# A change to a kernel

A Trainium2 kernel in Tile. Each change is traced through the code before it is run; then its result is given, and at the end why.

## The inputs

From the reference program:

~~~python
D_MODEL = 1024
BATCH = 1
SEQ = 1024
DEPTH = 2
DEC_BATCH = 8
DEC_SEQ = 8
PAST_LEN = 8192
PAGE_SIZE = 128
N_MIXERS = 2
N_CONV_LAYERS = (DEPTH + 1) // 2
N_SSM_LAYERS = DEPTH // 2
CONV_WIDTH = 31
GROUP_SIZE = 16
N_GROUPS = D_MODEL // GROUP_SIZE
STATE_DIM = 64
D_FF = int(math.ceil(8 * D_MODEL / 3 / 256)) * 256
EPS = 1e-6
DT_MIN = 1e-3
DT_MAX = 1e-1
kernel_name = "hybrid_conformer_conv_s5_decoder_step"
~~~

The reference program's inputs, by name, type and shape:

~~~text
x_prompt: float32 [1, 1024, 1024]
x_sample: float32 [8, 8, 1024]
cache_conv: float32 [1, 8, 30, 1024]
state_ssm_re: float32 [1, 8, 64, 64]
state_ssm_im: float32 [1, 8, 64, 64]
norm_mix: float32 [2, 1024]
norm_ffn: float32 [2, 1024]
norm_final: float32 [1024]
conv_w_pw1: float32 [1, 1024, 2048]
conv_b_pw1: float32 [1, 2048]
conv_w_dw: float32 [1, 31, 1024]
conv_b_dw: float32 [1, 1024]
conv_ln_g: float32 [1, 1024]
conv_ln_b: float32 [1, 1024]
conv_w_pw2: float32 [1, 1024, 1024]
ssm_lam_re: float32 [1, 64, 64]
ssm_lam_im: float32 [1, 64, 64]
ssm_log_dt: float32 [1, 64]
ssm_b_re: float32 [1, 64, 64, 16]
ssm_b_im: float32 [1, 64, 64, 16]
ssm_c_re: float32 [1, 64, 16, 64]
ssm_c_im: float32 [1, 64, 16, 64]
ssm_d: float32 [1, 1024]
ssm_w_glu: float32 [1, 1024, 2048]
ssm_b_glu: float32 [1, 2048]
ffn_w_gate: float32 [2, 1024, 2816]
ffn_w_up: float32 [2, 1024, 2816]
ffn_w_down: float32 [2, 2816, 1024]
~~~

## The kernel

This version passes the check below. Parts that the changes do not touch are left out, as marked.

~~~python
import math
from contextlib import ExitStack, contextmanager
import concourse.bass as bass
import concourse.tile as tile
from concourse import mybir
from concourse._compat import with_exitstack
F32 = mybir.dt.float32
F32R = mybir.dt.float32r
I32 = mybir.dt.int32
AF = mybir.ActivationFunctionType
ALU = mybir.AluOpType
P = 128
D = 1024
NFB = D // P
SEQ = 1024
NB, NS = 8, 8
L = 8
NCK = SEQ // L
NCOL = NB + NCK
NT = L * NCOL
DFF = 2816
NFF = DFF // P
W = 31
HIST = W - 1
WIN = HIST + NS
NM = 5
PADC = NM - 1
LAG = 2
G, C, PS = 64, 16, 64
GF = P // C
GU = GF // 2
NU = G // GU
NLV = 7
EPS = 1e-6
TB = 102
CH = ((0, 408), (408, 408), (816, 272))
K_GM0, K_GF0, K_GM1, K_GF1, K_GFIN = 0, 8, 16, 24, 32
K_B1V, K_B1G, K_BDW, K_LNG, K_LNB, K_BGV, K_BGG = 40, 48, 56, 64, 72, 80, 88
K_TAP = 96
K_DREP = K_TAP + NFB * W
K_GREP = K_DREP + G
K_MC = K_GREP + G
K_MJ = K_MC + C
K_SIG = K_MJ + L
K_KR, K_KI = K_SIG + 1, K_SIG + 2
K_ID = K_SIG + 4
K_RJ = K_ID + P
NK = K_RJ + P + L
@with_exitstack
def decoder_kernel(ctx: ExitStack, tc: tile.TileContext, A):
    nc = tc.nc
    V, S, PE, GP, SP = nc.vector, nc.scalar, nc.tensor, nc.gpsimd, nc.sync
    cpool = ctx.enter_context(tc.tile_pool(name="cpool", bufs=1))
    spool = ctx.enter_context(tc.tile_pool(name="spool", bufs=2))
    wpool = ctx.enter_context(tc.tile_pool(name="wpool", bufs=3))
    bpool = ctx.enter_context(tc.tile_pool(name="bpool", bufs=32))
    psum = ctx.enter_context(tc.tile_pool(name="psum", bufs=6, space=bass.MemoryType.PSUM))
    paux = ctx.enter_context(tc.tile_pool(name="paux", bufs=2, space=bass.MemoryType.PSUM))
    dram = ctx.enter_context(tc.tile_pool(name="dram", bufs=1, space=bass.MemoryType.DRAM))
    cst = cpool.tile([P, NK], F32, name="cst")
    ident = cst[:, K_ID : K_ID + P]
    ones = cpool.tile([P, P], F32, name="ones")
    GP.memset(ones, 1.0)
    def big(name, dt=F32):
        return bpool.tile([P, NT], dt, tag="big", name=name)
    def claim(t):
        GP.memset(t[:, :1], 0.0)
    @contextmanager
    def later(n):
        at = tc.cur_priority
        tc.cur_priority = at + n
        yield
        tc.cur_priority = at
    def col(k, i=0):
        return cst[:, k + i : k + i + 1]
    def mm_bank(name):
        return psum.tile([P, 512], F32, tag="mm", name=name)
    def aux_bank(name):
        return paux.tile([P, 512], F32, tag="aux", name=name)
    def banks(name):
        return [mm_bank(f"{name}_{i}") for i in range(3)]
    def fetch_weight(src, name):
        w = wpool.tile([P, D], F32, tag="w", name=name, bufs=2)
        SP.dma_start(w, src)
        return w, name
    def split_weight(w, name):
        wh = wpool.tile([P, D], F32R, tag="wh", name=f"{name}h")
        S.activation(wh, w, AF.Copy)
        wl = wpool.tile([P, D], F32R, tag="wl", name=f"{name}l")
        V.tensor_sub(wl, w, wh.bitcast(F32))
        return wh, wl
    def load_weight(src, name):
        return split_weight(*fetch_weight(src, name))
    def product(ps, w, wcols, x, first, last, chunks=range(len(CH))):
        wh, wl = w[0][:, wcols], w[1][:, wcols]
        for i, (a, b) in enumerate(((wh, x[0]), (wh, x[1]), (wl, x[0]))):
            for c in chunks:
                o, n = CH[c]
                PE.matmul(ps[c][:, :n], a, b[:, o : o + n], start=first and i == 0, stop=last and i == 2)
    def kcols(k):
        return slice(k * P, (k + 1) * P)
    def split_scaled(x, gain, name):
        h = big(f"{name}h", F32R)
        S.activation(h, x, AF.Copy, scale=gain)
        lo = big(f"{name}l", F32R)
        V.scalar_tensor_tensor(lo, x, gain, h.bitcast(F32), op0=ALU.mult, op1=ALU.subtract)
        return h, lo
    def split(x, name):
        h = big(f"{name}h", F32R)
        S.activation(h, x, AF.Copy)
        lo = big(f"{name}l", F32R)
        V.tensor_sub(lo, x, h.bitcast(F32))
        return h, lo
    def blocks_of(o, n):
        return [(b, min(TB, o + n - b)) for b in range(o, o + n, TB)]
    def feature_sum(accs, o, n, scale, add, name):
        bl = blocks_of(o, n)
        ps = aux_bank(f"{name}ps")
        for c, (b, m) in enumerate(bl):
            for i, acc in enumerate(accs):
                PE.matmul(
                    ps[:m, c : c + 1], acc[:, b : b + m], ones[:, 0:1], start=i == 0, stop=i == len(accs) - 1
                )
        s = spool.tile([TB, len(bl)], F32, tag="st", name=f"{name}s", bufs=6)
        m = bl[-1][1]
        nf = len(bl) if m == TB else len(bl) - 1
        if m < TB:
            GP.memset(s, 1.0)
            V.tensor_scalar(s[:m, nf:], ps[:m, nf : nf + 1], scale, add, op0=ALU.mult, op1=ALU.add)
        V.tensor_scalar(s[:, :nf], ps[:TB, :nf], scale, add, op0=ALU.mult, op1=ALU.add)
        return s
    def inv_sqrt(s, name):
        sh = list(s.shape)
        q, t = [spool.tile(sh, F32, tag="st", name=f"{name}{i}", bufs=6) for i in "qt"]
        V.tensor_scalar(q.bitcast(I32), s.bitcast(I32), -0.5, float(0x5F3759DF), op0=ALU.mult, op1=ALU.add)
        for _ in range(3):
            V.tensor_mul(t, q, s)
            V.scalar_tensor_tensor(t, t, -0.5, q, op0=ALU.mult, op1=ALU.mult)
            V.scalar_tensor_tensor(q, t, 1.5, q, op0=ALU.add, op1=ALU.mult)
        return q
    def diagonal(q, o, n, name, pool=None):
        if pool is None:
            dg = big(f"{name}dg")
        else:
            dg = pool.tile([P, CH[0][1]], F32, tag="dg", name=f"{name}dg", bufs=2)
        bl = blocks_of(o, n)
        nf = len(bl) if bl[-1][1] == TB else len(bl) - 1
        V.tensor_mul(
            dg[:TB, : nf * TB].rearrange("p (c t) -> p c t", t=TB),
            ident[:TB, :TB].unsqueeze(1).to_broadcast([TB, nf, TB]),
            q[:, :nf].unsqueeze(2).to_broadcast([TB, nf, TB]),
        )
        if nf < len(bl):
            m = bl[-1][1]
            V.tensor_mul(dg[:TB, nf * TB : n], ident[:TB, :m], q[:, nf : nf + 1].to_broadcast([TB, m]))
        return dg
    def spread(q, out, o, n, name, pool=None, at=0):
        dg = diagonal(q, o, n, name, pool)
        for i, (co, cn) in enumerate(CH):
            if o <= co < o + n:
                ps = aux_bank(f"{name}p{i}")
                PE.matmul(ps[:, :cn], ones[:TB], dg[:TB, co - o : co - o + cn], start=True, stop=True)
                S.activation(out[:, co - at : co - at + cn], ps[:, :cn], AF.Copy)
    def spread_steps(q, ps, o, n, name):
        dg = diagonal(q, o, n, name)
        for j in range(o // NCOL, (o + n) // NCOL):
            PE.matmul(
                ps[:, :NCOL],
                cst[:TB, K_RJ + L - j : K_RJ + L - j + P],
                dg[:TB, j * NCOL - o : (j + 1) * NCOL - o],
                start=j == 0,
                stop=j == L - 1,
            )
    class SquareSum:
        def __init__(self, name, engines=(V,), piece=big):
            self.name, self.engines, self.piece, self.out, self.k = name, engines, piece, None, 0
            self.acc = [None] * len(engines)
        def add(self, x, fb, o=0, n=NT):
            c = slice(o, o + n)
            e = fb % len(self.engines)
            if self.acc[e] is None:
                self.acc[e] = big(f"{self.name}acc{e}")
            if fb == e:
                S.activation(self.acc[e][:, c], x[:, c], AF.Square)
            else:
                self.k += 1
                t = self.piece(f"{self.name}sq{self.k}")
                S.activation(t[:, :n], x[:, c], AF.Square)
                self.engines[e].tensor_add(self.acc[e][:, c], self.acc[e][:, c], t[:, :n])
        def inv(self, o, n):
            nm = f"{self.name}_{o}"
            return inv_sqrt(feature_sum(self.acc, o, n, 1.0 / D, EPS, nm), nm)
        def rstd(self, o=0, n=NT):
            if self.out is None:
                self.out = big(f"{self.name}b")
            spread(self.inv(o, n), self.out, o, n, f"{self.name}_{o}")
            return self.out
    xt = []
    SP.dma_start(cst, A["cst"])
    first_w = []
    for fb in range(NFB):
        t = big(f"x{fb}")
        SP.dma_start(t, A["xT"][fb * P : (fb + 1) * P])
        xt.append(t)
        if fb < 2:
            first_w.append(fetch_weight(A["pw1"][fb * NFB], f"p{'vg'[fb]}0"))
    xn = []
    for fb in range(NFB):
        xn.append(split_scaled(xt[fb], col(K_GM0, fb), f"c{fb}"))
        if fb < 2:
            first_w[fb] = split_weight(*first_w[fb])
    ss = SquareSum("r0")
    for fb in range(NFB):
        ss.add(xt[fb], fb)
    rs = ss.rstd()
    ssm = {}
    def ssm_parameters():
        cp = [P, G]
        n = [0]
        scratch = [[big(f"scr{i}"), 0] for i in range(3)]
        e, et = big("epow"), big("epowT")
        for t in [t for t, _ in scratch] + [e, et]:
            claim(t)
        def small(keep=False, w=1):
            if keep:
                n[0] += 1
                return cpool.tile(cp, F32, name=f"sk{n[0]}")
            place = next(p for p in scratch if p[1] + w <= NT // G)
            t, o = place
            place[1] = o + w
            return t[:, o * G : (o + w) * G]
# ... lines 232 to 258 left out
        V.tensor_scalar(q, q, magic, None, op0=ALU.subtract)
# ... lines 260 to 266 left out
        V.tensor_scalar(r, r, -pi, pi, op0=ALU.max, op1=ALU.min)
        m8 = small(True)
        V.tensor_mul(m8, mag, mag)
        V.tensor_mul(m8, m8, m8)
# ... lines 271 to 273 left out
        V.tensor_scalar(fh, fh, 768.0, None, op0=ALU.subtract)
# ... lines 275 to 277 left out
        zc = cpool.tile([P, NLV, G], F32, name="zc")
        zs = cpool.tile([P, NLV, G], F32, name="zs")
# ... lines 280 to 283 left out
        V.tensor_scalar(tq, tr, magic, None, op0=ALU.add)
        V.tensor_scalar(tq, tq, magic, None, op0=ALU.subtract)
# ... lines 286 to 289 left out
        V.tensor_scalar(tq, tr, magic, None, op0=ALU.add)
        V.tensor_scalar(tq, tq, magic, None, op0=ALU.subtract)
# ... lines 292 to 294 left out
        for y, x in ((tq, tr), (a, r)):
            V.tensor_scalar(y, x, -1.0, None, op0=ALU.mult)
            V.tensor_tensor(y, y, x, op=ALU.max)
            V.tensor_scalar(y, y, -1.0, math.pi / 2, op0=ALU.mult, op1=ALU.add)
        den, inv, t1 = small(), small(), small()
        V.tensor_mul(den, lr, lr)
        V.tensor_mul(t1, li, li)
        V.tensor_add(den, den, t1)
        V.reciprocal(inv, den)
        sn, cs = small(), small()
        S.activation(sn, r, AF.Sin)
        S.activation(cs, a, AF.Sin)
        S.activation(zsf, tr, AF.Sin)
        S.activation(zcf, tq, AF.Sin)
        V.tensor_scalar(zsf, zsf, col(K_SIG), None, op0=ALU.mult)
        ar, ai = small(), small()
        V.tensor_mul(ar, mag, cs)
        V.tensor_mul(ai, mag, sn)
        nr, cfr, cfi, t2 = small(), small(), small(), small()
        V.tensor_scalar(nr, ar, 1.0, None, op0=ALU.subtract)
        V.tensor_mul(den, den, inv)
        V.tensor_scalar(den, den, -1.0, 2.0, op0=ALU.mult, op1=ALU.add)
        V.tensor_mul(den, den, inv)
        V.tensor_mul(cfr, nr, lr)
        V.tensor_mul(t1, ai, li)
# ... lines 320 to 324 left out
        V.tensor_mul(cfi, cfi, den)
        kcr, kci = small(True), small(True)
        V.tensor_scalar(t1, cfi, col(K_KI), None, op0=ALU.mult)
        V.scalar_tensor_tensor(kcr, cfr, col(K_KR), t1, op0=ALU.mult, op1=ALU.add)
        V.tensor_scalar(t1, cfr, col(K_KI), None, op0=ALU.mult)
        V.scalar_tensor_tensor(kci, cfi, col(K_KR), t1, op0=ALU.mult, op1=ALU.subtract)
        def cmul(outr, outi, xr, xi):
            V.tensor_mul(t1, xr, ar)
            V.tensor_mul(t2, xi, ai)
            V.tensor_sub(outr, t1, t2)
            V.tensor_mul(t1, xr, ai)
            V.tensor_mul(t2, xi, ar)
            V.tensor_add(outi, t1, t2)
        Ar = cpool.tile([P, G, L + 1], F32, name="Ar")
        Ai = cpool.tile([P, G, L + 1], F32, name="Ai")
        V.tensor_copy(Ar[:, :, 0], col(K_KR).to_broadcast(cp))
        V.tensor_copy(Ai[:, :, 0], col(K_KI).to_broadcast(cp))
        for t in range(L):
            cmul(Ar[:, :, t + 1], Ai[:, :, t + 1], Ar[:, :, t], Ai[:, :, t])
        p8, q8 = small(True), small(True)
        V.tensor_copy(p8[:PS], Ar[:PS, :, L])
        V.tensor_copy(p8[PS:], Ai[PS:, :, L])
# ... lines 347 to 353 left out
        ed = dram.tile([2, C, L, G, P], F32, name="edup")
        ssm.update(Ar=Ar, Ai=Ai, m8=m8, zc=zc, zs=zs, kcr=kcr, kci=kci, p8=p8, q8=q8, e=e, et=et, ed=ed)
        for nm in ("v1", "w1", "tt", "tc", "ts"):
            ssm[nm] = [dram.tile([P, D], F32, name=f"st_{nm}{fb}") for fb in range(NFB)]
    def transpose_powers():
        e, et = ssm["e"], ssm["et"]
        for b in range(2):
            ps = aux_bank(f"et{b}")
            for j in range(4):
                jj = b * 4 + j
                PE.transpose(ps[:, j * P : (j + 1) * P], e[:, jj * P : (jj + 1) * P], ident)
            S.activation(et[:, b * 512 : (b + 1) * 512], ps, AF.Copy)
    def replicate_powers(c0, n):
        et, ed = ssm["et"], ssm["ed"]
        for c in range(c0, c0 + n):
            for r in range(2):
                SP.dma_start(
                    ed[r, c].rearrange("j g h -> g j h"),
                    et[r * G : (r + 1) * G, : L * P].rearrange("g (j h) -> g j h", h=P),
                )
    def ssm_tables(pool, u):
        fb, half = u // 2, u % 2
# ... lines 376 to 378 left out
        def buf():
            n[0] += 1
            return pool.tile([P, 576], F32, tag="b", name=f"b{u}_{n[0]}")
        def keep(t, kind):
            SP.dma_start(ssm[kind][fb][:, half * 512 : (half + 1) * 512], t[:, :512])
# ... lines 384 to 397 left out
        bc = pool.tile([P, 5, GU, C], F32, tag="bc", name=f"bc{u}", bufs=2)
# ... lines 399 to 406 left out
        w1 = buf()
        S.activation(w1[:, :512].rearrange("p (g c t) -> p g c t", c=C, t=L), wev[:, :, :, 1:], AF.Copy)
        keep(w1, "w1")
        x0, x1 = [pool.tile([P, GU, C], F32, tag="x0", name=f"x{u}_{i}", bufs=4) for i in range(2)]
# ... lines 411 to 416 left out
        S.activation(
            xr[:, :512].rearrange("p (g c j) -> p g c j", c=C, j=L),
            x0.unsqueeze(3).to_broadcast([P, GU, C, L]),
            AF.Copy,
        )
        ps = aux_bank(f"kr{u}")
        for g in range(GU):
            PE.matmul(ps[:, g * P : (g + 1) * P], xr[:, g * P : (g + 1) * P], wev[:, g, :, :L], start=True, stop=True)
        dd = pool.tile([P, GU, C], F32, tag="x0", name=f"dd{u}", bufs=4)
        V.tensor_mul(
# ... lines 427 to 434 left out
        tv = tt[:, :512].rearrange("p (gc i) -> p gc i", i=L)
        V.tensor_scalar(tv, kv, col(K_MJ, 0), None, op0=ALU.mult)
        for s in range(1, L):
            V.scalar_tensor_tensor(
                tv[:, :, s:], kv[:, :, : L - s], col(K_MJ, s), tv[:, :, s:], op0=ALU.mult, op1=ALU.add
            )
        keep(tt, "tt")
# ... lines 442 to 464 left out
    with tc.tile_pool(name="conv", bufs=2) as cv:
        def pointwise(fb):
            if fb == 0:
                wv, wg = first_w
            else:
                wv = load_weight(A["pw1"][fb], f"pv{fb}")
                wg = load_weight(A["pw1"][NFB + fb], f"pg{fb}")
            pv, pg = banks(f"pv{fb}"), banks(f"pg{fb}")
            if fb == 0:
                for k in range(NFB):
                    product(pv, wv, kcols(k), xn[k], k == 0, k == NFB - 1)
                    product(pg, wg, kcols(k), xn[k], k == 0, k == NFB - 1)
            else:
                for p, w in ((pv, wv), (pg, wg)):
                    for k in range(NFB):
                        product(p, w, kcols(k), xn[k], k == 0, k == NFB - 1)
            v, sg = big(f"v{fb}"), big(f"sg{fb}")
            for p, (o, n) in zip(pv, CH):
                V.tensor_mul(v[:, o : o + n], p[:, :n], rs[:, o : o + n])
            for p, (o, n) in zip(pg, CH):
                V.tensor_mul(sg[:, o : o + n], p[:, :n], rs[:, o : o + n])
            S.activation(sg, sg, AF.Sigmoid, bias=col(K_B1G, fb))
            V.scalar_tensor_tensor(v, v, col(K_B1V, fb), sg, op0=ALU.add, op1=ALU.mult)
            return v
        def toeplitz(wr, fb, q):
            shp = [P, 2 * NM, C, L]
            t = cv.tile(shp, F32, tag="tz", name=f"tz{fb}_{q}", bufs=3)
            (V if fb >= NFB - 2 and q % 2 else GP).tensor_mul(
                t,
                wr[:, q * 2 * NM : (q + 1) * 2 * NM].unsqueeze(2).to_broadcast(shp),
                cst[:, K_MC : K_MC + C].unsqueeze(1).unsqueeze(3).to_broadcast(shp),
            )
            return t
        def relayout(fb, v):
            f0 = slice(fb * P, (fb + 1) * P)
            vj = v.rearrange("p (j n) -> p j n", n=NCOL)
            vs = dram.tile([P, L, NCK], F32, name=f"vs{fb}")
            SP.dma_start(vs, vj[:, :, NB:])
            u = big(f"u{fb}")
            uv = u[:, : GF * (PADC + NCK)].rearrange("p (g n) -> p g n", g=GF)
            GP.memset(uv[:, :, :PADC], 0.0)
            SP.dma_start(uv[:, :, PADC:], vs.rearrange("(g c) j n -> (c j) g n", g=GF))
            tail = cv.tile([P, L, 4], F32, tag="tail", name=f"tail{fb}")
            V.tensor_copy(tail, vj[:, :, NCOL - 4 :])
            SP.dma_start(A["vtail"][f0], tail)
            win = cv.tile([P, NB, WIN], F32, tag="win", name=f"win{fb}")
            SP.dma_start(win, A["cache"][f0])
            V.tensor_copy(win[:, :, HIST:].rearrange("p b j -> p j b"), vj[:, :, :NB])
            SP.dma_start(A["vwin"][f0], win)
            y = big(f"y{fb}")
            ysm = y.rearrange("p (j n) -> p j n", n=NCOL)[:, :, :NB].rearrange("p j b -> p b j")
            V.tensor_scalar(ysm, win[:, :, 0:NS], col(K_TAP, fb * W), None, op0=ALU.mult)
            for k in range(1, W):
                V.scalar_tensor_tensor(
                    ysm, win[:, :, k : k + NS], col(K_TAP, fb * W + k), ysm, op0=ALU.mult, op1=ALU.add
                )
            wr = cv.tile([P, GF * NM, L], F32, tag="wr", name=f"wr{fb}")
            SP.dma_start(wr, A["wrep"][fb])
            return uv, wr, y
        def depthwise(fb, uv, wr, y):
            yu = big(f"yu{fb}")
            yuv = yu[:, : GF * NCK].rearrange("p (g n) -> p g n", g=GF)
            ys = dram.tile([P, L, NCK], F32, name=f"ys{fb}")
            for h in range(2):
                ps = aux_bank(f"dw{fb}_{h}")
                for g in range(GU):
                    if g % 2 == 0:
                        tz = toeplitz(wr, fb, h * 2 + g // 2)
                    for m in range(NM):
                        PE.matmul(
                            ps[:, g * P : (g + 1) * P],
                            tz[:, (g % 2) * NM + m].rearrange("p c i -> p (c i)"),
                            uv[:, h * GU + g, PADC - m : PADC - m + NCK],
                            start=m == 0,
                            stop=m == NM - 1,
                        )
                S.activation(yu[:, h * 512 : (h + 1) * 512], ps, AF.Copy)
                hp = slice(h * PS, (h + 1) * PS)
                SP.dma_start(
# ... lines 544 to 546 left out
        def moments(fb):
            bias = col(K_BDW, fb)
            if fb < NFB // 2:
                if fb == 0:
                    ln["s"] = big("lnsum")
                    V.tensor_scalar(ln["s"], yt[0], bias, None, op0=ALU.add)
                else:
                    V.scalar_tensor_tensor(ln["s"], yt[fb], bias, ln["s"], op0=ALU.add, op1=ALU.add)
                if fb < NFB // 2 - 1:
                    return
                ln["c"], ln["q"] = big("lnc"), big("lnsq")
                spread(feature_sum([ln["s"]], 0, NT, 2.0 / D, 0.0, "lc"), ln["c"], 0, NT, "lc")
                V.scalar_tensor_tensor(ln["s"], ln["c"], -float(NFB // 2), ln["s"], op0=ALU.mult, op1=ALU.add)
                for k in range(fb + 1):
# ... lines 561 to 566 left out
        def deviations(fb):
            V.scalar_tensor_tensor(yt[fb], yt[fb], col(K_BDW, fb), ln["c"], op0=ALU.add, op1=ALU.subtract)
            if fb == 0:
                S.activation(ln["q"], yt[fb], AF.Square)
            else:
                t = big(f"lnd{fb}")
                S.activation(t, yt[fb], AF.Square)
                V.tensor_add(ln["q"], ln["q"], t)
        staged, ln = [], {}
        silu = spool.tile([P, 1], F32, tag="silu", name="silu", bufs=1)
        GP.memset(silu, 0.0)
        for fb in range(NFB + LAG):
            if fb < NFB:
# ... lines 580 to 586 left out
    with tc.tile_pool(name="lnp", bufs=2) as lp:
        def chunk_tile(tag, name, bufs=2):
            return lp.tile([P, CH[0][1]], F32, tag=tag, name=name, bufs=bufs)
        scales = []
        for o, n in CH:
            y = yt[NFB - 1]
            c = slice(o, o + n)
            V.scalar_tensor_tensor(
                y[:, c], y[:, c], col(K_BDW, NFB - 1), ln["c"][:, c], op0=ALU.add, op1=ALU.subtract
            )
            V.tensor_add(ln["s"][:, c], ln["s"][:, c], y[:, c])
# ... lines 598 to 600 left out
            bl = blocks_of(o, n)
            ps = aux_bank(f"ln{o}")
            nb = len(bl)
            for i, x in enumerate((ln["s"], ln["q"])):
                for k, (b, m) in enumerate(bl):
                    at = i * nb + k
                    PE.matmul(ps[:m, at : at + 1], x[:, b : b + m], ones[:, 0:1], start=True, stop=True)
            var, sm = [lp.tile([TB, nb], F32, tag="ls", name=f"ls{o}_{i}", bufs=4) for i in range(2)]
            m = bl[-1][1]
            parts = [(TB, 0, nb)]
            if m < TB:
                GP.memset(var, 1.0)
                GP.memset(sm, 1.0)
                parts = [(TB, 0, nb - 1), (m, nb - 1, nb)]
            for m, c0, c1 in parts:
                V.tensor_scalar(sm[:m, c0:c1], ps[:m, c0:c1], 1.0 / D, None, op0=ALU.mult)
                V.tensor_scalar(var[:m, c0:c1], ps[:m, nb + c0 : nb + c1], 1.0 / D, EPS, op0=ALU.mult, op1=ALU.add)
            sq = lp.tile([TB, nb], F32, tag="lm", name=f"lm{o}", bufs=2)
            V.tensor_mul(sq, sm, sm)
# ... lines 620 to 623 left out
            for nm, t in (("r", q), ("m", sm)):
                out = chunk_tile(f"ln{nm}", f"ln{nm}{o}", 3)
                spread(t, out, o, n, f"l{nm}{o}", lp, o)
                pair.append(out)
            scales.append(pair)
        yn = [(big(f"n{fb}h", F32R), big(f"n{fb}l", F32R)) for fb in range(NFB)]
        for (o, n), (lr, lm) in zip(CH, scales):
            c = slice(o, o + n)
            for fb in range(NFB):
                y = yt[fb][:, c]
                V.tensor_mul(y, y, lr[:, :n])
                V.tensor_sub(y, y, lm[:, :n])
                S.activation(y, y, AF.Silu, bias=col(K_LNB, fb), scale=col(K_LNG, fb))
                h, lo = yn[fb]
                S.activation(h[:, c], y, AF.Copy)
                V.tensor_sub(lo[:, c], y, h[:, c].bitcast(F32))
    xt = []
    ahead = 3
    p2w = [load_weight(A["pw2"][fb], f"pw2_{fb}") for fb in range(ahead)]
    p2p = [[None] * len(CH) for _ in range(ahead)]
    for ci in range(len(CH)):
        for fb in range(ahead):
            p2p[fb][ci] = mm_bank(f"p2_{fb}_{ci}")
        for k in range(NFB):
            for fb in range(ahead):
                product(p2p[fb], p2w[fb], kcols(k), yn[k], k == 0, k == NFB - 1, (ci,))
        if ci == 0:
            for fb in range(NFB):
                xt.append(big(f"xr{fb}"))
                SP.dma_start(xt[fb], A["xT"][fb * P : (fb + 1) * P])
        for fb in range(ahead):
            o, n = CH[ci]
            V.tensor_add(xt[fb][:, o : o + n], xt[fb][:, o : o + n], p2p[fb][ci][:, :n])
    for fb in range(ahead, NFB):
        t = xt[fb]
        w = load_weight(A["pw2"][fb], f"pw2_{fb}")
        ps = banks(f"p2_{fb}")
        for k in range(NFB):
            product(ps, w, kcols(k), yn[k], k == 0, k == NFB - 1)
        for p, (o, n) in zip(ps, CH):
            V.tensor_add(t[:, o : o + n], t[:, o : o + n], p[:, :n])
        if fb == ahead:
            with later(1000):
                ssm_parameters()
    def ffn(layer, gain, name, piece, on_chunk, on_block=None, extra=None, before_last=None):
        ss = SquareSum(name)
        xn = []
        for fb in range(NFB):
            xn.append(split_scaled(xt[fb], col(gain, fb), f"{name}x{fb}"))
            ss.add(xt[fb], fb)
        rs = ss.rstd()
        mids = {}
        def half(kind, f, p):
            w = load_weight(A[kind][layer, f], f"{name}{kind}{f}")
            for k in range(NFB):
                product(p, w, kcols(k), xn[k], k == 0, k == NFB - 1)
        def scaled(p, f, kind):
            t = big(f"{name}{kind}t{f}")
            for q, (o, n) in zip(p, CH):
                V.tensor_mul(t[:, o : o + n], q[:, :n], rs[:, o : o + n])
            return t
        def gate(f):
            p = banks(f"{name}g{f}")
            half("gate", f, p)
            t = scaled(p, f, "g")
            S.activation(t, t, AF.Silu)
            return t
        def up(f, s):
            p = banks(f"{name}u{f}")
            half("up", f, p)
            t = scaled(p, f, "u")
            V.tensor_mul(t, t, s)
            mids[f] = split(t, f"{name}m{f}")
        def down(fs):
            ws = {f: load_weight(A["down"][layer, f], f"{name}d{f}") for f in fs}
            for fb in range(NFB):
                p = banks(f"{name}d{fs[0]}_{fb}")
                for f in fs:
                    product(p, ws[f], kcols(fb), mids[f], f == fs[0], f == fs[-1])
                for q, (o, n) in zip(p, CH):
                    V.tensor_add(xt[fb][:, o : o + n], xt[fb][:, o : o + n], q[:, :n])
        for f in range(NFF):
            s = gate(f)
            if f >= 2 and f % 2 == 0:
                down((f - 2, f - 1))
            up(f, s)
            if extra is not None:
                extra(f)
        if before_last is not None:
            before_last()
        fs = (NFF - 2, NFF - 1)
        ws = {f: load_weight(A["down"][layer, f], f"{name}d{f}") for f in fs}
        ss = SquareSum(f"{name}n", (GP, V), piece)
        for o, n in CH:
            for fb in range(NFB):
                p = mm_bank(f"{name}e{o}_{fb}")
                for f in fs:
                    (wh, wl), (mh, ml) = ws[f], mids[f]
                    for i, (a, b) in enumerate(((wh, mh), (wh, ml), (wl, mh))):
                        PE.matmul(
                            p[:, :n],
                            a[:, kcols(fb)],
                            b[:, o : o + n],
                            start=f == fs[0] and i == 0,
                            stop=f == fs[1] and i == 2,
                        )
                V.tensor_add(xt[fb][:, o : o + n], xt[fb][:, o : o + n], p[:, :n])
                if on_block is not None:
                    on_block(fb, o, n)
                ss.add(xt[fb], fb, o, n)
            on_chunk(ss, o, n)
    with tc.tile_pool(name="tab", bufs=8) as tab:
        def tables(f):
            if f == 0:
                transpose_powers()
            if 1 <= f <= 4:
                replicate_powers((f - 1) * 4, 4)
            if 5 <= f < 5 + NU:
                ssm_tables(tab, f - 5)
        def piece(name):
            return tab.tile([P, 576], F32, tag="b", name=name)
        stash = {}
        def load_stash(fb):
            stash[fb] = {}
            for nm in ("v1", "w1", "tt", "tc", "ts"):
                if fb >= 3 and nm in ("tc", "ts"):
                    t = wpool.tile([P, D], F32, tag="wh" if nm == "tc" else "wl", name=f"ld_{nm}{fb}")
                else:
                    t = big(f"ld_{nm}{fb}")
                SP.dma_start(t[:, :D], ssm[nm][fb])
                stash[fb][nm] = t
        hs = [dram.tile([P, L, NCOL], F32, name=f"hs{fb}") for fb in range(NFB)]
        rsu = cpool.tile([P, NCOL], F32, name="rsu")
        step_ps = []
        def store_x(fb, o, n):
            js = slice(o // NCOL, (o + n) // NCOL)
            SP.dma_start(hs[fb][:, js], xt[fb][:, o : o + n].rearrange("p (j n) -> p j n", n=NCOL))
        def step_scales(ss, o, n):
            q = ss.inv(o, n)
            if o == 0:
                step_ps.append(aux_bank("steps"))
            spread_steps(q, step_ps[0], o, n, f"steps{o}")
            if o + n == NT:
                V.tensor_copy(rsu, step_ps[0][:, :NCOL])
        def stash_head():
            load_stash(0)
        ffn(0, K_GF0, "f0", piece, step_scales, store_x, extra=tables, before_last=stash_head)
    yn = []
    su = {}
    def load_u(fb):
        su[fb] = big(f"su{fb}").rearrange("p (g n) -> p g n", g=GF)
        SP.dma_start(su[fb], hs[fb].rearrange("(g c) j n -> (c j) g n", g=GF))
    with tc.tile_pool(name="ssm", bufs=6) as sm:
        s0 = sm.tile([P, G, NB], F32, tag="s0", name="s0", bufs=1)
        SP.dma_start(s0, A["s0"])
        pend = sm.tile([P, G, NB], F32, tag="pend", name="pend", bufs=1)
        fc = sm.tile([P, G], F32, tag="fc", name="fc", bufs=1)
        fs = sm.tile([P, G], F32, tag="fs", name="fs", bufs=1)
        def swapped(fb):
            V.tensor_mul(su[fb], su[fb], rsu.unsqueeze(1).to_broadcast([P, GF, NCOL]))
            st = stash[fb]
            v1 = st["v1"][:, :D].rearrange("p (g h q) -> p g h q", h=2, q=PS)
            v1s = big(f"v1s{fb}")
            v1x = v1s[:, :D].rearrange("p (g h q) -> p g h q", h=2, q=PS)
            w1 = st["w1"]
            w1s = big(f"w1s{fb}")
            for i in range(2):
                S.activation(v1x[:, :, i], v1[:, :, 1 - i], AF.Copy)
                S.activation(w1s[i * PS : (i + 1) * PS, :D], w1[(1 - i) * PS : (2 - i) * PS, :D], AF.Copy)
            st.update(v1v=v1, v1x=v1x, w1s=w1s)
        def state_space(fb):
            st = stash[fb]
            uv, v1, v1x, w1, w1s = su[fb], st["v1v"], st["v1x"], st["w1"], st["w1s"]
            yu = big(f"syu{fb}")
            for hf in range(2):
                g0 = fb * GF + hf * GU
                gs = slice(g0, g0 + GU)
# ... lines 801 to 803 left out
                rot, rt, cw = [sm.tile([P, 576], F32, tag="r", name=f"r{fb}_{hf}_{i}") for i in range(3)]
# ... lines 805 to 808 left out
                swv = sw[:, : GU * (NCOL + 1)].rearrange("p (g n) -> p g n", g=GU)
                pst = aux_bank(f"pq{fb}_{hf}")
                for pr in range(2):
                    p1 = mm_bank(f"p1_{fb}_{hf}_{pr}")
                    p1v = p1[:, : 2 * NCOL].rearrange("p (g n) -> p g n", g=2)
                    for i in range(2):
                        gl = hf * GU + pr * 2 + i
                        PE.matmul(
                            p1v[:, i], v1[:, gl].rearrange("p h q -> p (h q)"), uv[:, gl], start=True, stop=True
                        )
                        k = pr * 2 + i
                        PE.matmul(
                            pst[:, k * NCK : (k + 1) * NCK],
                            v1x[:, gl].rearrange("p h q -> p (h q)"),
                            uv[:, gl, NB:],
                            start=True,
                            stop=True,
                        )
                    q = slice(pr * 2, pr * 2 + 2)
                    V.tensor_mul(rotv[:, q], p1v[:, :, NB:], cosv[:, q])
                    S.activation(pend[:, g0 + pr * 2 : g0 + pr * 2 + 2], p1v[:, :, :NB], AF.Copy)
                V.tensor_mul(rt[:, :512], pst, st["ts"][:, o : o + 512])
                V.tensor_add(rot[:, :512], rot[:, :512], rt[:, :512])
                for k in range(GU):
# ... lines 833 to 839 left out
                    )
                S.activation(cwv[:, :, :NB], s0[:, gs], AF.Copy)
                GP.memset(cwv[:, :, NB : NB + 1], 0.0)
                GP.memset(swv[:, :, : NB + 1], 0.0)
                V.tensor_mul(cwv[:, :, NB + 1 :], rtv, cosv)
                V.tensor_mul(swv[:, :, NB + 1 :], rtv, sinv)
                GP.tensor_copy(fc[:, gs], cwv[:, :, NCOL])
                GP.tensor_copy(fs[:, gs], swv[:, :, NCOL])
                for pr in range(2):
                    py = mm_bank(f"py{fb}_{hf}_{pr}")
                    pyv = py[:, : 2 * NCOL].rearrange("p (g n) -> p g n", g=2)
                    for i in range(2):
                        k = pr * 2 + i
                        gl = hf * GU + k
                        gc = slice(gl * P, (gl + 1) * P)
                        PE.matmul(pyv[:, i], st["tt"][:, gc], uv[:, gl], start=True, stop=False)
                        PE.matmul(pyv[:, i], w1[:, gc], cwv[:, k, :NCOL], start=False, stop=False)
                        PE.matmul(pyv[:, i], w1s[:, gc], swv[:, k, :NCOL], start=False, stop=True)
                    gl = hf * GU + pr * 2
                    S.activation(yu[:, gl * NCOL : (gl + 2) * NCOL], py[:, : 2 * NCOL], AF.Gelu_apprx_tanh)
            ys = dram.tile([P, L, NCOL], F32, name=f"gs{fb}")
# ... lines 861 to 866 left out
        for fb in range(1, 3):
            load_u(fb)
            load_stash(fb)
        for fb in range(NFB):
# ... lines 871 to 876 left out
        fx = sm.tile([P, G], F32, tag="fx", name="fx", bufs=1)
# ... lines 878 to 881 left out
        s0x = sm.tile([P, G, NB], F32, tag="s0x", name="s0x", bufs=1)
        SP.dma_start(s0x, A["s0x"])
        shp = [P, G, NB]
        V.tensor_mul(s0, s0, ssm["p8"].unsqueeze(2).to_broadcast(shp))
        V.tensor_mul(s0x, s0x, ssm["q8"].unsqueeze(2).to_broadcast(shp))
        V.tensor_add(s0, s0, s0x)
        V.tensor_add(s0, s0, pend)
        SP.dma_start(A["sts"], s0)
    xt = []
    for fb in range(NFB):
        t = big(f"xg{fb}")
        SP.dma_start(t, hs[fb].rearrange("p j n -> p (j n)"))
        xt.append(t)
        wv = load_weight(A["glu"][fb], f"gv{fb}")
        wg = load_weight(A["glu"][NFB + fb], f"gg{fb}")
        pv, pg = banks(f"gv{fb}"), banks(f"gg{fb}")
        if fb == 0:
            for k in range(NFB):
                product(pg, wg, kcols(k), yn[k], k == 0, k == NFB - 1)
                product(pv, wv, kcols(k), yn[k], k == 0, k == NFB - 1)
        else:
            for p, w in ((pg, wg), (pv, wv)):
                for k in range(NFB):
                    product(p, w, kcols(k), yn[k], k == 0, k == NFB - 1)
        sg = big(f"gs_{fb}")
        for p, (o, n) in zip(pg, CH):
            S.activation(sg[:, o : o + n], p[:, :n], AF.Sigmoid, bias=col(K_BGG, fb))
        for p, (o, n) in zip(pv, CH):
            V.scalar_tensor_tensor(
                sg[:, o : o + n], p[:, :n], col(K_BGV, fb), sg[:, o : o + n], op0=ALU.add, op1=ALU.mult
            )
        V.tensor_add(xt[fb], xt[fb], sg)
    def finish(ss, o, n):
        rs = ss.rstd(o, n)
        for fb in range(NFB):
            y = fin.tile([P, CH[0][1]], F32, tag="o", name=f"o{fb}_{o}")
            V.scalar_tensor_tensor(
                y[:, :n], xt[fb][:, o : o + n], col(K_GFIN, fb), rs[:, o : o + n], op0=ALU.mult, op1=ALU.mult
            )
            SP.dma_start(A["yT"][fb * P : (fb + 1) * P, o : o + n], y[:, :n])
    with tc.tile_pool(name="fin", bufs=8) as fin:
        def piece(name):
            return fin.tile([P, CH[0][1]], F32, tag="sq", name=name, bufs=4)
        ffn(1, K_GF1, "f1", piece, finish)
_OUT = {
    "yT": (D, NT),
    "vtail": (D, L, 4),
    "vwin": (D, NB, WIN),
    "stp": (P, G),
    "sts": (P, G, NB),
}
def _layout(i):
    import numpy as np
    f32 = np.float32
    a = {}
    xp = i["x_prompt"][0].reshape(NCK, L, D).transpose(2, 1, 0)
    xs = i["x_sample"].transpose(2, 1, 0)
    a["xT"] = np.concatenate([xs, xp], axis=2).reshape(D, NT)
    def blocks(w):
        k, n = w.shape
        return w.reshape(k // P, P, n // P, P).transpose(2, 1, 0, 3).reshape(n // P, P, k)
    a["pw1"] = blocks(i["conv_w_pw1"][0])
    a["pw2"] = blocks(i["conv_w_pw2"][0])
    a["glu"] = blocks(i["ssm_w_glu"][0])
    a["gate"] = np.stack([blocks(w) for w in i["ffn_w_gate"]])
    a["up"] = np.stack([blocks(w) for w in i["ffn_w_up"]])
    a["down"] = i["ffn_w_down"].reshape(2, NFF, P, D)
    def feat(v):
        return v.reshape(-1, P).T
    wdw = i["conv_w_dw"][0]
    cst = np.zeros((P, NK), f32)
    for k, v in (
        (K_GM0, i["norm_mix"][0]),
        (K_GM1, i["norm_mix"][1]),
        (K_GF0, i["norm_ffn"][0]),
        (K_GF1, i["norm_ffn"][1]),
        (K_GFIN, i["norm_final"]),
        (K_B1V, i["conv_b_pw1"][0]),
        (K_BDW, i["conv_b_dw"][0]),
# ... lines 961 to 967 left out
    def per_channel(v):
        return np.repeat(v.reshape(G, C).T, L, axis=0)
# ... lines 970 to 987 left out
    def states(v):
        return np.concatenate([v.T, v.T], axis=0)
# ... lines 990 to 992 left out
    c = np.stack([i["ssm_c_re"][0], i["ssm_c_im"][0]]).transpose(0, 1, 3, 2)
    gain = np.broadcast_to(i["norm_mix"][1].reshape(1, G, 1, C), (1, G, PS, C))
    bc = np.concatenate([b, c, gain]).reshape(5, NU, GU, PS, C).transpose(1, 3, 0, 2, 4)
    a["sBC"] = np.concatenate([bc, bc], axis=1)
    bv = b.reshape(2, NU, GU, PS, C).transpose(1, 4, 0, 2, 3)
# ... lines 998 to 1002 left out
def _unlayout(r, cache):
    import numpy as np
    y = r["yT"].reshape(D, L, NCOL)
    y_sample = y[:, :, :NB].transpose(2, 1, 0)
    y_prompt = y[:, :, NB:].transpose(2, 1, 0).reshape(1, SEQ, D)
    tail = r["vtail"].transpose(2, 1, 0).reshape(4 * L, D)[4 * L - HIST :]
    win = r["vwin"].transpose(1, 2, 0)[:, NS:]
    stp = r["stp"].reshape(2, PS, G).transpose(0, 2, 1)
    sts = r["sts"].reshape(2, PS, G, NB).transpose(0, 3, 2, 1)
    out = (y_prompt, y_sample, tail[None, None], win[None], stp[0][None, None], stp[1][None, None], sts[0][None], sts[1][None])
    return tuple(np.ascontiguousarray(o) for o in out)
def kernel(**inputs):
    import numpy as _np
    import concourse.bacc as _bacc
    import concourse.tile as _tile
    from concourse import mybir as _mybir
    from concourse.bass_utils import run_bass_kernel_spmd as _run
    arrays = _layout({k: _np.asarray(v) for k, v in inputs.items()})
    nc = _bacc.Bacc("TRN2", target_bir_lowering=False, num_devices=1)
    aps = {}
    for k, v in arrays.items():
        aps[k] = nc.dram_tensor(f"in_{k}", v.shape, _mybir.dt.from_np(v.dtype), kind="ExternalInput").ap()
    for k, shape in _OUT.items():
        aps[k] = nc.dram_tensor(f"out_{k}", shape, F32, kind="ExternalOutput").ap()
    with _tile.TileContext(nc) as tc:
        decoder_kernel(tc, aps)
    r = _run(nc, [{f"in_{k}": v for k, v in arrays.items()}], core_ids=[0])
# ... lines 1030 to 1032 left out
~~~

## The check

Each version is built for the chip and then run in the instruction-level simulator with its race detector on. The run must end, and the outputs must be finite and agree with the reference within bounds. A version can fail by a data race, a semaphore race, a deadlock, NaN or inf, wrong values, a read of memory that it has not written, or a refusal by the build. The simulator fills memory that was never written with NaN and refuses most reads of bytes that still belong to an earlier tile. Tile gives a tile its slot at its first write; tiles of one tag take their slots in the order in which the code first writes them, while other ready work may be reordered; a deadlock over slots is found when the kernel is built. The race detector takes semaphore waits and drains, with what follows from them, as order. Queue order serves between TensorE's matmuls and transposes, except in the row-tile case below; on another engine it does not order a compute instruction's write after an earlier compute instruction's read, whatever the distance. It also counts as data races, when nothing orders them, two engines on one PSUM bank and 32-partition quadrant, reads included; two matmuls from different row tiles of one tiling mode into one bank and quadrant; and two Pool instructions in which different Q7 cores both read or both write the same 16 partitions, the cores being counted from each operand's start partition. A wait on an engine's compute instruction covers its earlier compute instructions. Most reads of SBUF or PSUM bytes last written under another tensor's name are refused, padding included.

## Change 1, to the kernel above

~~~diff
--- before.py
+++ after.py
@@ -172,28 +172,28 @@
                 stop=j == L - 1,
             )
     class SquareSum:
-        def __init__(self, name, engines=(V,), piece=big):
-            self.name, self.engines, self.piece, self.out, self.k = name, engines, piece, None, 0
-            self.acc = [None] * len(engines)
+        def __init__(self, name, pool_blocks=(), piece=big):
+            self.name, self.piece, self.out, self.k = name, piece, None, 0
+            self.groups = [b for b in (pool_blocks, [f for f in range(NFB) if f not in pool_blocks]) if b]
+            self.acc = [None] * len(self.groups)
         def add(self, x, fb, o=0, n=NT):
             c = slice(o, o + n)
-            e = fb % len(self.engines)
+            e = 0 if fb in self.groups[0] else 1
             if self.acc[e] is None:
                 self.acc[e] = big(f"{self.name}acc{e}")
-            if fb == e:
+            if fb == self.groups[e][0]:
                 S.activation(self.acc[e][:, c], x[:, c], AF.Square)
             else:
                 self.k += 1
                 t = self.piece(f"{self.name}sq{self.k}")
                 S.activation(t[:, :n], x[:, c], AF.Square)
-                self.engines[e].tensor_add(self.acc[e][:, c], self.acc[e][:, c], t[:, :n])
+                (GP if e < len(self.groups) - 1 else V).tensor_add(self.acc[e][:, c], self.acc[e][:, c], t[:, :n])
         def inv(self, o, n):
             nm = f"{self.name}_{o}"
             return inv_sqrt(feature_sum(self.acc, o, n, 1.0 / D, EPS, nm), nm)
-        def rstd(self, o=0, n=NT):
-            if self.out is None:
-                self.out = big(f"{self.name}b")
-            spread(self.inv(o, n), self.out, o, n, f"{self.name}_{o}")
+        def rstd(self):
+            self.out = big(f"{self.name}b")
+            spread(self.inv(0, NT), self.out, 0, NT, self.name)
             return self.out
     xt = []
     SP.dma_start(cst, A["cst"])
@@ -665,7 +665,7 @@
         if fb == ahead:
             with later(1000):
                 ssm_parameters()
-    def ffn(layer, gain, name, piece, on_chunk, on_block=None, extra=None, before_last=None):
+    def ffn(layer, gain, name, piece, pool_blocks, on_chunk, on_block=None, extra=None, before_last=None):
         ss = SquareSum(name)
         xn = []
         for fb in range(NFB):
@@ -713,7 +713,8 @@
             before_last()
         fs = (NFF - 2, NFF - 1)
         ws = {f: load_weight(A["down"][layer, f], f"{name}d{f}") for f in fs}
-        ss = SquareSum(f"{name}n", (GP, V), piece)
+        ss = SquareSum(f"{name}n", pool_blocks, piece)
+        after = iter(())
         for o, n in CH:
             for fb in range(NFB):
                 p = mm_bank(f"{name}e{o}_{fb}")
@@ -731,7 +732,13 @@
                 if on_block is not None:
                     on_block(fb, o, n)
                 ss.add(xt[fb], fb, o, n)
-            on_chunk(ss, o, n)
+                if fb >= 2:
+                    next(after, None)
+            for _ in after:
+                pass
+            after = on_chunk(ss, o, n)
+        for _ in after:
+            pass
     with tc.tile_pool(name="tab", bufs=8) as tab:
         def tables(f):
             if f == 0:
@@ -760,6 +767,8 @@
             SP.dma_start(hs[fb][:, js], xt[fb][:, o : o + n].rearrange("p (j n) -> p j n", n=NCOL))
         def step_scales(ss, o, n):
             q = ss.inv(o, n)
+            yield
+            yield
             if o == 0:
                 step_ps.append(aux_bank("steps"))
             spread_steps(q, step_ps[0], o, n, f"steps{o}")
@@ -767,7 +776,7 @@
                 V.tensor_copy(rsu, step_ps[0][:, :NCOL])
         def stash_head():
             load_stash(0)
-        ffn(0, K_GF0, "f0", piece, step_scales, store_x, extra=tables, before_last=stash_head)
+        ffn(0, K_GF0, "f0", piece, (0, 2, 4, 6), step_scales, store_x, extra=tables, before_last=stash_head)
     yn = []
     su = {}
     def load_u(fb):
@@ -912,17 +921,34 @@
             )
         V.tensor_add(xt[fb], xt[fb], sg)
     def finish(ss, o, n):
-        rs = ss.rstd(o, n)
-        for fb in range(NFB):
-            y = fin.tile([P, CH[0][1]], F32, tag="o", name=f"o{fb}_{o}")
-            V.scalar_tensor_tensor(
-                y[:, :n], xt[fb][:, o : o + n], col(K_GFIN, fb), rs[:, o : o + n], op0=ALU.mult, op1=ALU.mult
-            )
-            SP.dma_start(A["yT"][fb * P : (fb + 1) * P, o : o + n], y[:, :n])
-    with tc.tile_pool(name="fin", bufs=8) as fin:
+        q = ss.inv(o, n)
+        yield
+        dg = diagonal(q, o, n, f"fin{o}", fin)
+        ps = aux_bank(f"fin{o}")
+        PE.matmul(ps[:, :n], ones[:TB], dg[:TB, :n], start=True, stop=True)
+        rs = ps
+        if o + n < NT:
+            rs = fin.tile([P, CH[0][1]], F32, tag="rs", name=f"fin{o}r", bufs=2)
+            S.activation(rs[:, :n], ps[:, :n], AF.Copy)
+        yield
+        for pr in range(NFB // 2):
+            y = fin.tile([P, 2, CH[0][1]], F32, tag="o", name=f"o{pr}_{o}", bufs=4)
+            for i in range(2):
+                fb = pr * 2 + i
+                if o + n < NT:
+                    S.activation(y[:, i, :n], xt[fb][:, o : o + n], AF.Copy, scale=col(K_GFIN, fb))
+                    GP.tensor_mul(y[:, i, :n], y[:, i, :n], rs[:, :n])
+                else:
+                    V.scalar_tensor_tensor(
+                        y[:, i, :n], xt[fb][:, o : o + n], col(K_GFIN, fb), rs[:, :n], op0=ALU.mult, op1=ALU.mult
+                    )
+            out = A["yT"][pr * 2 * P : (pr + 1) * 2 * P, o : o + n].rearrange("(f p) n -> p f n", p=P)
+            SP.dma_start(out, y[:, :, :n])
+            yield
+    with tc.tile_pool(name="fin", bufs=2) as fin:
         def piece(name):
             return fin.tile([P, CH[0][1]], F32, tag="sq", name=name, bufs=4)
-        ffn(1, K_GF1, "f1", piece, finish)
+        ffn(1, K_GF1, "f1", piece, (0, 1), finish)
 _OUT = {
     "yT": (D, NT),
     "vtail": (D, L, 4),
~~~

### Trace

1. Hunks in order.
 - `SquareSum` takes `pool_blocks`, builds `self.groups`, and picks the accumulator and engine from them. `rstd` loses `o`, `n` and makes `out` on each call.
 - `ffn` gains `pool_blocks`, keeps `after` (an iterator), steps it from `fb >= 2`, drains it per chunk and at the end.
 - `step_scales` becomes a generator with two bare yields; it touches `st` tiles, the `steps` aux bank, `big` diagonals and `rsu`.
 - The first `ffn` call passes `(0, 2, 4, 6)`.
 - `finish` becomes a generator with tags `dg`, `rs`, `o` (now [P, 2, 408]) in `fin`, and one aux bank per chunk.
 - The pool `fin` gets `bufs=2`; the second `ffn` call passes `(0, 1)`.

2. Groups by hand. For `SquareSum("r0")`, `pool_blocks=()` is dropped by `if b`, so groups is one list 0..7. Then `e` is 0 for all fb, fb 0 squares directly into acc0, and `e < len(self.groups) - 1` is 0 < 0, so the adds run on V. With (0,2,4,6) the groups are evens and odds: fb 0 and fb 1 initialise, evens add on GP, odds on V. With (0,1): fb 0 initialises acc0, fb 1 adds on GP; fb 2 initialises acc1, fb 3 to 7 add on V. Is any accumulator column added to before it is written? `if fb == self.groups[e][0]` fires at the first fb of each group in every chunk, over that chunk's columns, so no. Each of the eight blocks is counted once. GP operands are `acc` and a `piece`, both SBUF.

3. Generator stepping. Chunk 0 steps the empty `iter(())`, for which `next(after, None)` returns None. At its end `after` is gen(0), not yet started. In chunk 1, fb 0 and 1 do their adds on columns 408:816; at fb 2 gen(0) runs `ss.inv(0, 408)`. Could it see a partial sum? All eight adds on 0:408 were written in chunk 0, ahead in program order, and chunk 1 writes only 408:816. Tile orders the reads after those writes. The arguments are bound when the generator is created, so `o` and `n` are not the later loop values. Those columns are final.

4. `step_scales`, middle and last trip. Fb 2 runs inv, fb 3 passes the second yield, fb 4 takes `steps` and runs j = 0..2. Gen(408) does j = 3..5 in chunk 2, and gen(816) is drained after the loop with j = 6, 7, then `o + n == NT` copies `rsu`. The final `for _ in after: pass` makes this certain, and state space reads `rsu` later. The accumulation group has `start` only at j = 0; matmuls now falling between go to `mm` banks or to the other aux bank, and the zero region is one bank, so the open sum survives. On aux slots: inv0 takes one, steps the other, inv408 and inv816 reuse the first after its V read. The order of first writes is the same as before. `big` sees acc0, acc1, then three diagonals, with no new `big` tile between them. No slot cycle appears.

5. The `st` tag holds 6 tiles and each inv writes 3. `q` of gen(0) is now read at fb 4 of chunk 1 (ffn 0) or fb 3 (ffn 1), before gen(408) writes its own three at fb 2 of chunk 2. It never needs more than the six.

6. `rstd`. Uses left are `ss.rstd()` for r0 and in `ffn`, each once over the full width. `spread(..., 0, NT, self.name)` uses the `big` diagonal and fills three chunks of `out`. The sliced call in `finish` is gone, along with its `big` tiles, so `big` pressure falls.

7. `finish`, chunk 0 inside chunk 1's loop: fb 2 inv, fb 3 diagonal, matmul, copy to `rs`, fb 4 to 7 the four `pr`. Yields number six and steps number six; the drain ends the generator. Diagonal for n = 408: four blocks of 102, all of `dg[:TB, :408]` written. For n = 272: nf = 2 writes 0:204, then m = 68 writes 204:272, so `dg[:TB, :272]` is complete. Row values of `q` 68..101 in the last column come from `GP.memset(s, 1.0)` and are finite against zero ident entries. The matmul is 102 rows by 272 or 408 columns, one bank. Every byte the matmul reads has a writer.

8. Operand legality. For chunks 0 and 1, `S.activation(..., AF.Copy, scale=col(K_GFIN, fb))` uses a [P,1] pointer scale, which ACTIVATE takes. `GP.tensor_mul` has y and `rs` in SBUF, because `rs` is replaced by the `fin` tile when `o + n < NT`. Does the Pool engine ever see PSUM? Only the last chunk (816 + 272 = 1088) keeps `rs = ps`, and that goes to `V.scalar_tensor_tensor` with `xt` in SBUF: one PSUM input, which the Trainium skill's PSUM page allows. Values: x·gain·rstd in both branches.

9. Races in `finish`. S writes y, GP rewrites it in place, SP reads it: RAW and WAW on one tile, with semaphores from Tile. In the last chunk only V reads the bank after PE. Pool operands all start at partition 0, so core k has the same 16 partitions in each instruction, and a conflict between different cores does not arise.

10. Output DMA. Rows `pr*256 : (pr+1)*256` seen as "(f p) n -> p f n" give [128, 2, n], matching `y[:, :, :n]`; f = i pairs with fb = pr*2+i. The multi-dim side steps rows only in DRAM; the SBUF side stays within its partition. Both halves of y up to n are written before the DMA.

11. Space, with fin open. big 32 × 4352 = 139264. wpool 8192 + 12288 + 12288 = 32768. cpool: cst 764 × 4 = 3056, padded 3072; ones 512; five kept [P,64] 1280; zc, zs 3584; Ar, Ai 4608; rsu 544; total 13600. spool: six `st` at 64 plus silu 32 = 416. Sum 186048. fin: dg 3264, rs 3264, o 4 × 3264 = 13056, sq 4 × 1632 = 6528; total 26112. All: 212160 against 224 − 16 KiB less small reserves, about 212,800, leaving about 650 bytes, with padding taken as 32 bytes per partition. With rows padded to 128 bytes, the base becomes 186624 and fin 26624, that is 213248, over by more than 400. The padding rule "32×128B" fits 32 bytes on each of 128 partitions. Parts of `ssm_parameters` are left out; the printed `ssm.update` names only the kept tiles already counted. The total is tight but fits on this reading.

12. Slot order in `fin`: `dg`, `rs` and `o` cycle per chunk with consumers issued in the same generator; `sq` pieces are consumed by the adjacent add. The generator for one chunk is drained before the next is made, so a tile never waits on something written later. The pool closes after `ffn` returns, hence after the last drain.

13. Weighing. Arithmetic, ordering, slots and operands close. The remaining risk is the SBUF total in step 11, a build refusal if padding or further reserves exceed about 650 bytes. The riskiest new access is the Pool multiply by `rs`, closed by `rs = fin.tile(...)` under `if o + n < NT`. The forecast is a pass.

Verdict before the run: it passes the check (chance of passing: 84 in 100).

### Result

The version passed the check.

## Why change 1 passed

A near version produced NaN or inf:

~~~text
output 0 (1, 1024, 1024): relative error nan (under 2e-2 is asked for); farthest at (0, 0, 768): nan for -2.495178699493408; 196608 of 1048576 elements are not finite
output 1 (8, 8, 1024): relative error nan (under 2e-2 is asked for); farthest at (0, 0, 768): nan for -3.858654499053955; 12288 of 65536 elements are not finite
output 2 (1, 1, 30, 1024): relative error 5.236e-07 (under 2e-2 is asked for); farthest at (0, 0, 27, 373): 1.6212949752807617 for 1.6212979555130005
output 3 (1, 8, 30, 1024): relative error 2.861e-07 (under 2e-2 is asked for); farthest at (0, 5, 23, 439): -1.536213755607605 for -1.5362168550491333
[cut]
~~~

From that version to this one:

~~~diff
--- before.py
+++ after.py
@@ -715,5 +715,5 @@
         ws = {f: load_weight(A["down"][layer, f], f"{name}d{f}") for f in fs}
         ss = SquareSum(f"{name}n", pool_blocks, piece)
-        after = None
+        after = iter(())
         for o, n in CH:
             for fb in range(NFB):
@@ -733,6 +733,8 @@
                     on_block(fb, o, n)
                 ss.add(xt[fb], fb, o, n)
-                if after is not None and fb >= 2:
+                if fb >= 2:
                     next(after, None)
+            for _ in after:
+                pass
             after = on_chunk(ss, o, n)
         for _ in after:
@@ -922,5 +924,4 @@
         q = ss.inv(o, n)
         yield
-        yield
         dg = diagonal(q, o, n, f"fin{o}", fin)
         ps = aux_bank(f"fin{o}")
~~~

The easiest place to break was the end of each `finish` generator. A generator left suspended when `after = on_chunk(ss, o, n)` rebinds the name loses the instructions it has not yet issued. This rule comes from the code.

Each chunk steps `after` at `fb` 2 to 7, six times. Here `finish` yields once after `inv`, once after `rs` and four times in the `pr` loop. Six steps therefore reach the yield behind the last `SP.dma_start(out, y[:, :, :n])`, and `for _ in after: pass` then ends the generator before the name is rebound.

The near version had a second bare `yield` after `inv`, so seven yields, and no drain inside the chunk loop. Its sixth step stopped after `pr` 2. `pr` 3, features 768 to 1023, was never issued for the first two chunks; the drain after the loop saved only the third.

The message fits. The first two chunks hold 816 / 136 = 6 steps: 6 × 128 × 256 = 196608 prompt elements and 6 × 8 × 256 = 12288 sample elements, with feature 768 named in both. The NaN is likely the simulator's fill of output memory that no DMA wrote. By the count, either the removed yield or the added drain would suffice; neither was run alone.

On a chip. No chip run of this version is shown, and a pass in the simulator leaves that open.

The trace in hindsight. Step 7 decided it: "Yields number six and steps number six; the drain ends the generator", which recounts as 1 + 1 + 4 yields against `fb` 2 to 7. Step 12 adds that the drain comes before the next generator is made. Step 13, though, named the SBUF total as the remaining risk and the Pool multiply by `rs` as the riskiest new access, while the near run shows the generator's end was a weak place.

The sum in step 11 recounts: 186048 + 26112 = 212160, which is about 650 under about 212,800. It rested partly on left-out lines of `ssm_parameters` and on a guessed padding. The pass settles that the build finds space, which by the sums of step 11 rules out rows padded to 128 bytes.

To carry over. When straight-line emission becomes a generator stepped from another loop, count its yields against the steps each pass gives it, and check that it is drained before its name is rebound.
